# A change to a kernel

A Trainium2 kernel in raw Bass. Each change is traced through the code before it is run; then its result is given, and at the end why.

## The inputs

From the reference program:

~~~python
D_MODEL = 1024
BATCH = 1
SEQ = 512
DEPTH = 2
CHUNK = 64
MEM_LEN = 256
EPS = 1e-6
SC_DIM = 512
SC_WIDTH = 3
SSM_HEADS = 16
SSM_HEAD_DIM = 64
SSM_INNER = SSM_HEADS * SSM_HEAD_DIM
SSM_GROUPS = 2
SSM_STATE = 128
SSM_CONV = 4
SSM_CONV_DIM = SSM_INNER + 2 * SSM_GROUPS * SSM_STATE
GDN_HEADS = 8
GDN_DK = 128
GDN_DV = 128
GDN_CONV = 4
GDN_QK = GDN_HEADS * GDN_DK
GDN_V = GDN_HEADS * GDN_DV
SB_HEADS = 8
SB_HEAD_DIM = 64
SB_DIM = SB_HEADS * SB_HEAD_DIM
SB_BLOCK = 128
XA_HEADS = 4
XA_HEAD_DIM = D_MODEL // XA_HEADS
MOE_GROUPS = 4
MOE_EXPERTS_PER_GROUP = 8
MOE_EXPERTS = MOE_GROUPS * MOE_EXPERTS_PER_GROUP
MOE_TOPK = 2
MOE_FF = 512
MOE_BLOCK = 128
EVEN_SPLITS = (SC_DIM, 2 * SC_DIM, 3 * SC_DIM, 3 * SC_DIM + SSM_INNER, 3 * SC_DIM + SSM_INNER + SSM_CONV_DIM)
EVEN_IN = 3 * SC_DIM + SSM_INNER + SSM_CONV_DIM + SSM_HEADS
EVEN_MIX = SC_DIM + SSM_INNER
GDN_QKV = 2 * GDN_QK + GDN_V
ODD_IN = GDN_QKV + GDN_V + 2 * GDN_HEADS + 3 * SB_DIM
~~~

The reference program's inputs, by name, type and shape:

~~~text
x: float32 [1, 512, 1024]
mem: float32 [1, 256, 1024]
mem_norm: float32 [1024]
final_norm: float32 [1024]
norm_mix: float32 [2, 1024]
norm_xa: float32 [2, 1024]
norm_ffn: float32 [2, 1024]
xa_wq: float32 [2, 1024, 1024]
xa_wk: float32 [2, 1024, 1024]
xa_wv: float32 [2, 1024, 1024]
xa_wo: float32 [2, 1024, 1024]
moe_w_group: float32 [2, 1024, 4]
moe_b_group: float32 [2, 4]
moe_w_expert: float32 [2, 1024, 32]
moe_b_expert: float32 [2, 32]
moe_w_gate: float32 [2, 32, 1024, 512]
moe_w_up: float32 [2, 32, 1024, 512]
moe_w_down: float32 [2, 32, 512, 1024]
ev_w_in: float32 [1, 1024, 4112]
ev_sc_conv: float32 [1, 3, 512]
ev_ssm_conv_w: float32 [1, 4, 1536]
ev_ssm_conv_b: float32 [1, 1536]
ev_ssm_dt_bias: float32 [1, 16]
ev_ssm_a_log: float32 [1, 16]
ev_ssm_d: float32 [1, 16]
ev_ssm_norm: float32 [1, 1024]
ev_w_out: float32 [1, 1536, 1024]
od_w_in: float32 [1, 1024, 5648]
od_gdn_conv: float32 [1, 4, 3072]
od_gdn_dt_bias: float32 [1, 8]
od_gdn_a_log: float32 [1, 8]
od_gdn_norm: float32 [1, 128]
od_w_out: float32 [1, 1536, 1024]
~~~

## The kernel

This version passes the check below. Parts that the changes do not touch are left out, as marked.

~~~python
from contextlib import ExitStack
import numpy as np
import concourse.bass as bass
from concourse import mybir
F32, I32 = mybir.dt.float32, mybir.dt.int32
ALU = mybir.AluOpType
ACT = mybir.ActivationFunctionType
AX = mybir.AxisListType
P = 128
D = 1024
KD = D // P
SEQ = 512
NT = SEQ // P
MEM = 256
# ... lines 15 to 17 left out
SSM_H, SSM_P, SSM_G, SSM_N = 16, 64, 2, 128
SSM_INNER = SSM_H * SSM_P
XBC = SSM_INNER + 2 * SSM_G * SSM_N
GH, GDK = 8, 128
SBH, SBD = 8, 64
XH = 4
NE, NG, EPG = 32, 4, 8
# ... lines 25 to 27 left out
PAIRS = NE // 2
WSLOTS = 6
BLK = 4096
# ... lines 31 to 55 left out
    at, parts, where = 0, [], {}
# ... lines 57 to 81 left out
    cols["w_dt"] = weight_tiles(i["ev_w_in"][0][:, dt0:dt0 + SSM_H])
# ... lines 83 to 96 left out
class Ring:
    def __init__(self, banks, full, free):
        self.banks, self.full, self.free = banks, full, free
        self.filled = self.emptied = 0
    def fill(self):
        n = self.filled
        self.filled += 1
        return self.banks[n % len(self.banks)], n + 1
    def empty(self):
        n = self.emptied
        self.emptied += 1
        return self.banks[n % len(self.banks)], n + 1
    def all(self):
        return self.stored(self.filled)
    def stored(self, n):
        return n + len(self.banks)
class Links:
    def __init__(self, eng, sem):
        self.eng, self.sem, self.n = eng, sem, 0
# ... lines 116 to 120 left out
class Weights:
    def __init__(self, slots, full, free):
        self.slots, self.full, self.free = slots, full, free
        self.loaded = self.taken = self.owed = 0
    def first(self, mm):
        if self.owed:
            mm.then_inc(self.free, self.owed)
            self.owed = 0
    def load(self):
        n = self.loaded
        self.loaded += 1
        return self.slots[n % len(self.slots)], self.full[n % len(self.slots)], n + 1
    def take(self):
        n = self.taken
        self.taken += 1
        return self.slots[n % len(self.slots)], self.full[n % len(self.slots)], 16 * (n // len(self.slots) + 1)
class Core:
    def __init__(self, nc, ctx, aps, consts, small):
# ... lines 139 to 145 left out
        self.arena = sb("arena", 20992)
# ... lines 147 to 149 left out
        self.A = Ring(self.banks[:4], self.sem("act_bank_full"), self.sem("act_bank_free"))
        self.R = Ring(self.banks[4:], self.sem("dve_bank_full"), self.sem("dve_bank_free"))
        slots = [self.wring[:, i * BLK:(i + 1) * BLK] for i in range(WSLOTS)]
        self.W = self.W6 = Weights(slots, [self.sem(f"weights_full{i}") for i in range(WSLOTS)],
                                   self.sem("weights_free"))
        self.handed_back = []
        self.stage_ends = self.sem("stage_ends")
    def sem(self, name):
        if name not in self.sems:
            self.sems[name] = self.ctx.enter_context(self.nc.semaphore(name))
        return self.sems[name]
# ... lines 161 to 164 left out
    def c(self, name):
        at, n = self.cwhere[name]
        return self.constbuf[:, at:at + n]
    def s(self, name):
        at, n = self.swhere[name]
        return self.smallbuf[:, at:at + n]
    def at(self, off, n, **dims):
        v = self.arena[:, off:off + n]
        if dims:
            names = list(dims)
            v = v.rearrange(f"p ({' '.join(names)} x) -> p {' '.join(names)} x", **dims)
        return v
# ... lines 177 to 181 left out
    def __init__(self, k, src, n, gain, dst, keep=None, ready=None):
        self.k, self.src, self.n, self.gain, self.dst, self.keep, self.ready = k, src, n, gain, dst, keep, ready
# ... lines 184 to 187 left out
        self.junk = k.at(JUNK0, D)
# ... lines 189 to 239 left out
class MemoryRows:
    R_JOBS = 2 * NM
# ... lines 242 to 245 left out
        self.loaded, m0 = k.reserve("mem_loaded", 16)
        self.norm = Norm(k, lambda i: self.mem[:, i, :], NM, k.s("g_mem"), self.memT, ready=(self.loaded, m0 + 16))
    def load(self, pool, *free):
        pool.wait_ge(*free)
        pool.dma_start(self.mem, self.k.dram["mem"][0].rearrange("(j p) d -> p j d", p=P)).then_inc(self.loaded, 16)
class CrossAttention:
    def __init__(self, k, l):
        self.k, self.l = k, l
        self.uT = k.at(0, 4096, k=KD)
# ... lines 255 to 267 left out
    def loads(self):
        d, l = self.k.dram, self.l
        for w in ("xa_wk", "xa_wq", "xa_wv"):
            for n in range(2):
                yield d[w][l][:, n * 512:(n + 1) * 512].rearrange("(k p) n -> p k n", p=P)
        for j in range(2):
            yield d["xa_wo"][l][j * 512:(j + 1) * 512, :].rearrange("(k p) n -> p k n", p=P)
    def sp(self, sp):
# ... lines 276 to 364 left out
    def act(self, act):
        k = self.k
        self.norm.act(act)
        for n in range(2):
            for pair in range(2):
# ... lines 370 to 372 left out
                act.activation(self.kT[:, m:m + 2, :], bank.rearrange("p (a t) -> p a t", a=2),
                               ACT.Copy).then_inc(k.A.free, 1)
        for m in range(KD):
            bank, full = k.A.empty()
            act.wait_ge(k.A.full, full)
            act.activation(self.qT[:, m, :], bank, ACT.Copy,
                           scale=(D // XH) ** -0.5).then_inc(k.A.free, 1)
        for i in range(NT):
            for hp in range(2):
                bank, full = k.A.empty()
                act.wait_ge(self.mx, self.mx0 + 2 * i + hp + 1)
                for s in range(2):
                    hh = 2 * hp + s
                    ins = act.activation(self.prob[:, i, hh, :], bank[:, s * MEM:(s + 1) * MEM], ACT.Exp,
                                         bias=self.neg[:, 4 * i + hh:4 * i + hh + 1],
                                         accum_out=self.sum[:, 4 * i + hh:4 * i + hh + 1])
                ins.then_inc(k.A.free, 1)
        for n in range(2):
            for j in range(NM):
                bank, full = k.A.empty()
                act.wait_ge(k.A.full, full)
                act.activation(self.v[:, j, n * 512:(n + 1) * 512], bank,
                               ACT.Copy).then_inc(k.A.free, 1)
        for t in range(KD):
            bank, full = k.A.empty()
            act.wait_ge(k.A.full, full)
            act.activation(self.oT[:, t, :], bank, ACT.Copy).then_inc(k.A.free, 1)
    def dve(self, dve):
        k = self.k
        self.norm.dve(dve)
        first = self.a0 + 12
# ... lines 404 to 413 left out
        for hh in range(XH):
            for j in range(NM):
                bank, full = k.R.empty()
                dve.wait_ge(k.R.full, full)
                if hh >= 2:
                    dve.wait_ge(k.A.full, first + 12 + 2 * (hh - 2) + 2)
                dve.tensor_copy(self.pT[:, hh % 2, j, :], bank).then_inc(k.R.free, 1)
        add_rows(k, dve)
    def normalise(self, dve, i):
        k = self.k
        dve.wait_ge(k.A.free, k.A.stored(self.a0 + 12 + 2 * i + 2))
# ... lines 425 to 429 left out
    A_JOBS, R_JOBS, W_BLOCKS = 4 + 4 + 8 + 8 + 8, 2 * NT + 8 + 8, 8
def load_weights(k, sp, blocks):
    for src in blocks:
        slot, full, free = k.W.load()
        sp.wait_ge(k.W.free, free)
# ... lines 435 to 440 stand in the diff
        pe.wait_ge(full, got)
    for i in range(NT):
        for n in range(2):
            bank, free = k.R.fill()
# ... lines 445 to 455 left out
def add_rows(k, dve, between=None):
    for i in range(NT):
        for n in range(2):
# ... lines 459 to 461 left out
            dve.tensor_tensor(hs, hs, bank, ALU.add).then_inc(k.R.free, 1)
        if between and i == NT // 2 - 1:
            between(dve)
class PairSignals:
    def __init__(self, k, name):
        s = lambda what: k.sem(f"{name}_{what}")
        self.chosen = s("chosen")
        self.gated = s("gated")
# ... lines 470 to 477 left out
        self.silu = s("silu")
# ... lines 479 to 483 left out
class Moe:
    DVE_STEPS = 1
    def __init__(self, k, l):
        self.k, self.l = k, l
        self.uT = k.at(0, 4096, k=KD)
        self.xn = k.at(4096, 4096, i=NT)
        self.norm = Norm(k, lambda i: k.h[:, i, :], NT, k.s(f"g_ffn{l}"), self.uT, keep=self.xn)
        self.S = k.at(8192, 512, i=NT)
# ... lines 492 to 507 left out
        self.more_done = k.sem(f"more{l}_done")
        self.more_w = k.sem(f"more{l}_weights_full")
        self.npass = k.npass
    A_JOBS, R_JOBS, W_BLOCKS = 0, 2 * NT + 2, 6 * PAIRS
# ... lines 512 to 518 left out
    def sp(self, sp):
        k = self.k
        n0 = k.W.loaded
        with sp.Fori(0, PAIRS) as pair:
            for j, src in enumerate(self.pair_blocks(pair)):
                slot = k.W.slots[(n0 + j) % WSLOTS]
# ... lines 525 to 528 left out
        self.w0 = n0
        def again(g, pair):
            sp.wait_ge(self.more.sc_added, 8 * g + 2)
            for j, src in enumerate(self.pair_blocks(pair)):
                slot = k.W.slots[(n0 + j) % WSLOTS]
# ... lines 534 to 536 left out
    def further(self, eng, body, before=None, after=None):
# ... lines 538 to 548 left out
    def choose(self, dve, sg, g, b, pair, alone=False):
# ... lines 550 to 553 left out
        slots = self.S.rearrange("p i (e s) -> p i e s", e=2)
# ... lines 555 to 593 left out
    def gate_up(self, pe, sg, g, wait, w, alone=False, free_first=False):
# ... lines 595 to 610 left out
    def down(self, pe, sg, g, wait, w, alone=False):
# ... lines 612 to 655 left out
    def silu(self, act, sg, g, alone=False):
# ... lines 657 to 686 left out
        bank, free = k.R.fill()
# ... lines 688 to 695 left out
        bank, free = k.R.fill()
# ... lines 697 to 764 left out
        k, at, out = self.k, self.tmp, {}
# ... lines 766 to 809 left out
    def route(self, dve):
        k, t, link = self.k, self.route_tiles(), self.k.dlink
        logits = t["logits"]
        bank, full = k.R.empty()
# ... lines 814 to 841 left out
        def by_group(dst, v):
            ins = None
            for g in range(NG):
                ins = dve.tensor_tensor(dst[:, :, g * EPG:(g + 1) * EPG], v,
# ... lines 846 to 853 left out
        bank, full = k.R.empty()
# ... lines 855 to 865 left out
        dve.tensor_scalar(self.npass[:, self.l:self.l + 1], t["np"], 1.0, None, ALU.add).then_inc(self.passes, 1)
        dve.sem_inc(k.R.free, 1)
    def dve(self, dve):
# ... lines 869 to 894 left out
        self.further(dve, again, after=lambda: dve.drain().then_inc(self.more_done, 1))
    def pool(self, pool):
        pass
class Store:
    A_JOBS = R_JOBS = W_BLOCKS = 0
    def __init__(self, k):
        self.k = k
        self.sq, self.ms, self.rt = k.sem("final_sums"), k.sem("final_means"), k.sem("final_roots")
        self.rows, self.out, self.gain = k.sem("final_rows"), k.sem("out_stored"), k.sem("final_gain")
# ... lines 904 to 907 left out
    def sp(self, sp):
        k = self.k
        for i in range(NT):
            sp.wait_ge(self.rows, i + 1)
            sp.dma_start(k.dram["out"][0][i * P:(i + 1) * P, :], k.at(8192, NT * D, i=NT)[:, i, :]).then_inc(self.out, 16)
        sp.wait_ge(self.out, 16 * NT)
    def act(self, act):
        k = self.k
        for i in range(NT):
            if i:
                act.wait_ge(self.sq, i)
            act.activation(k.at(0, D), k.h[:, i, :], ACT.Square, accum_out=k.stat[:, i:i + 1]).then_inc(self.sq, 1)
        act.wait_ge(self.ms, 1)
        act.activation(k.stat[:, 8:12], k.stat[:, 4:8], ACT.Sqrt).then_inc(self.rt, 1)
    def dve(self, dve):
        k = self.k
        dve.wait_ge(self.sq, NT)
        dve.tensor_scalar(k.stat[:, 4:8], k.stat[:, 0:4], 1.0 / D, EPS, ALU.mult, ALU.add).then_inc(self.ms, 1)
# ... lines 926 to 928 left out
        for i in range(NT):
            dve.scalar_tensor_tensor(k.at(8192, NT * D, i=NT)[:, i, :], k.h[:, i, :], k.stat[:, 12 + i:13 + i],
                                     self.g, ALU.mult, ALU.mult).then_inc(self.rows, 1)
# ... lines 932 to 939 stand in the diff
        self.uT = k.at(0, 4096, k=KD)
        self.mixT = k.at(4096, 6144, k=MIXT)
        self.norm = Norm(k, lambda i: k.h[:, i, :], NT, k.s("g_mix0"), self.uT)
        self.memory = MemoryRows(k)
        self.xs = k.at(10240, 4096, i=NT)
# ... lines 945 to 949 left out
        self.xpad = k.at(6144, 2 * 516, b=2)
        self.acc = k.at(7176, 1024, b=2)
# ... lines 952 to 956 left out
        self.E = k.at(7168, 1024, b=2)
        self.cb = k.at(8192, 256, g=SSM_G)
        self.off = [k.at(8448, 512), k.at(20480, 512)]
        small = lambda j: k.at(9344 + 64 * j, 64, i=NT)
        (self.dt, self.adt, self.cum, self.ecum, self.tot, self.etot, self.toend, self.dte, self.t0,
# ... lines 962 to 969 stand in the diff
        self.dt_first = s("exponents_ready")
        self.cexp = s("cum_exp")
# ... lines 972 to 978 stand in the diff
            yield d["ev_w_in"][0][:, c * 512:(c + 1) * 512].rearrange("(k p) n -> p k n", p=P)
# ... lines 980 to 986 stand in the diff
        upper = k.c("upper").unsqueeze(1).broadcast_to([P, 4, P])
        for i in range(NT):
            if i:
                pool.wait_ge(k.R.full, self.chunk_r(i))
            xs = self.xs[:, i, :].rearrange("p (h d) -> p h d", h=SSM_H)
# ... lines 992 to 998 stand in the diff
            segment(1)
            pool.tensor_tensor(self.xdt.rearrange("p (h d) -> p h d", h=SSM_H), xs, spread(self.dt[:, i, :], SSM_P),
                               ALU.mult).then_inc(self.x_ready, 1)
            pool.tensor_tensor(self.xde.rearrange("p (h d) -> p h d", h=SSM_H), xs, spread(self.dte[:, i, :], SSM_P),
                               ALU.mult).then_inc(self.x_ready, 1)
            pool.wait_ge(self.x_ready, 3 * i + 2)
            pool.tensor_tensor(xs, xs, spread(k.s("d_skip"), SSM_P), ALU.mult).then_inc(self.x_ready, 1)
            segment(2)
            segment(3)
        self.memory.load(pool, k.R.free, k.R.stored(self.r0 + self.R_JOBS - 8 - MemoryRows.R_JOBS))
    def chunk_r(self, i):
        return self.r0 + 8 + 8 + 10 + 2 + 3 * i + 2 * max(i - 1, 0) + 2 * min(i, NT - 1)
# ... lines 1011 to 1016 stand in the diff
            pe.wait_ge(ring.free, free)
            for c in range(KD):
                mm = pe.matmul(bank, w[:, c, m * P:(m + 1) * P], self.uT[:, c, :], start=c == 0, stop=c == KD - 1)
                k.W.first(mm)
            mm.then_inc(ring.full, 1)
        def block():
            w, full, got = k.W.take()
            pe.wait_ge(full, got)
            return w.rearrange("p (k n) -> p k n", k=KD)
# ... lines 1026 to 1031 left out
        def turned(m):
            pe.wait_ge(self.silu, m + 1)
            bank, free = k.R.fill()
            pe.wait_ge(k.R.free, free)
            src = self.sil[:, m % 2, :] if m < 8 else self.bc[:, m - 8, :]
# ... lines 1037 to 1064 stand in the diff
            pe.wait_ge(k.R.free, free)
            pe.wait_ge(self.silu, 12)
            for g in range(SSM_G):
# ... lines 1068 to 1087 left out
            if i:
                pe.wait_ge(self.state_ready, 2 * i)
                for g in range(SSM_G):
                    bank, free = k.R.fill()
# ... lines 1092 to 1097 stand in the diff
            diagonal(bank, 0)
            segment(2)
# ... lines 1100 to 1105 stand in the diff
            mm = diagonal(bank, 3)
            mm.then_inc(k.R.full, 1)
            if i < NT - 1:
                for g in range(SSM_G):
                    bank, free = k.R.fill()
# ... lines 1111 to 1126 stand in the diff
            for half in range(2):
                bank, free = k.R.fill()
                pe.wait_ge(k.R.free, free)
                for a in range(4):
                    c = 4 * half + a
                    mm = pe.transpose(bank[:, a * P:(a + 1) * P], self.xs[:, i, c * P:(c + 1) * P], k.c("ident"))
                    k.W.first(mm)
# ... lines 1134 to 1139 stand in the diff
        for m in range(4):
            bank, full = k.A.empty()
            act.wait_ge(k.A.full, full)
            if m >= 2:
                act.wait_ge(k.R.free, k.R.stored(self.r0 + 8 + 2 * (m - 2) + 1))
            act.activation(self.cg[:, m % 2, :], bank, ACT.Copy).then_inc(k.A.free, 1)
        w, b = k.s("ssm_conv"), k.s("ssm_convb")
# ... lines 1147 to 1157 stand in the diff
                act.wait_ge(self.silu, m - 1)
            act.activation(self.xpad[:, m % 2, 3:3 + SEQ], bank, ACT.Copy)
            act.activation(self.acc[:, m % 2, :], bank, ACT.Identity, bias=b[:, m:m + 1],
                           scale=w[:, 4 * m + 3:4 * m + 4]).then_inc(k.A.free, 1)
# ... lines 1162 to 1199 stand in the diff
        link = k.dlink
        self.norm.dve(dve)
        w = k.s("sc_conv")
        dve.memset(self.pad3[:, :, 0:2], 0.0).then_inc(self.pads, 1)
        dve.memset(self.xpad[:, :, 0:3], 0.0).then_inc(self.pads, 1)
        dve.wait_ge(self.pads, 2)
        for m in range(4):
# ... lines 1207 to 1209 left out
            dve.wait_ge(k.A.free, k.A.stored(self.a0 + m + 1))
            dve.tensor_tensor(self.pad3[:, b, 2:2 + SEQ], self.cg[:, b, :], bank, ALU.mult).then_inc(k.R.free, 1)
            dve.wait_ge(k.R.free, k.R.stored(k.R.emptied))
# ... lines 1213 to 1220 left out
        def store(m):
            bank, full = k.R.empty()
# ... lines 1223 to 1239 stand in the diff
        dve.tensor_tensor(self.dt, bank[:, 0:64].rearrange("p (i h) -> p i h", i=NT), bias,
                          ALU.add).then_inc(k.R.free, 1)
        dve.wait_ge(k.R.free, k.R.stored(k.R.emptied))
        dve.sem_inc(self.dte_in, 1)
        dve.wait_ge(self.dte_out, 4)
# ... lines 1245 to 1261 stand in the diff
                              ALU.mult).then_inc(k.R.free, 1)
# ... lines 1263 to 1269 stand in the diff
            weigh(0)
            weigh(1)
            if i:
                for g in range(SSM_G):
                    bank, full = k.R.empty()
                    dve.wait_ge(k.R.full, full)
                    dve.tensor_tensor(self.off[g].rearrange("p (h d) -> p h d", h=8),
                                      bank.rearrange("p (h d) -> p h d", h=8),
                                      spread(self.ecum[:, i, 8 * g:8 * g + 8], SSM_P), ALU.mult).then_inc(k.R.free, 1)
                dve.wait_ge(k.R.free, k.R.stored(k.R.emptied))
# ... lines 1280 to 1282 left out
            for g in range(SSM_G):
                xs = self.xs[:, i, g * 512:(g + 1) * 512]
# ... lines 1285 to 1288 left out
                dve.tensor_tensor(xs, xs, bank, ALU.add).then_inc(k.R.free, 1)
            if i < NT - 1:
                for g in range(SSM_G):
# ... lines 1292 to 1297 left out
                    if i:
                        dve.tensor_tensor(st, st, bank, ALU.add).then_inc(k.R.free, 1)
                    else:
                        dve.tensor_copy(st, bank).then_inc(k.R.free, 1)
# ... lines 1302 to 1311 stand in the diff
        dve.wait_ge(self.roots, 1)
        link(dve.reciprocal(k.stat[:, 32:40], k.stat[:, 24:32]))
        for i in range(NT):
            y = self.xs[:, i, :].rearrange("p (g d) -> p g d", g=2)
# ... lines 1316 to 1324 left out
def softplus_tail(act, x, src, done, base):
    act.activation(x, src, ACT.Abs).then_inc(done, 1)
    act.wait_ge(done, base + 1)
    act.activation(x, x, ACT.Exp, scale=-1.0).then_inc(done, 1)
    act.wait_ge(done, base + 2)
    act.activation(x, x, ACT.Ln, bias=1.0).then_inc(done, 1)
# ... lines 1331 to 1347 left out
def half_turns():
# ... lines 1349 to 1372 left out
    a.extend(("gate", i) for i in range(NT))
    r.extend(("gated", i) for i in range(NT))
    return a, r
class Odd:
# ... lines 1377 to 1383 stand in the diff
        self.k = k
        self.uT = k.at(0, 4096, k=KD)
        self.mixT = k.at(4096, 6144, k=MIXT)
        self.norm = Norm(k, lambda i: k.h[:, i, :], NT, k.s("g_mix1"), self.uT)
# ... lines 1388 to 1393 left out
        self.xpad = k.at(18432, 2 * 516, b=2)
        self.acc = k.at(19464, 1024, b=2)
# ... lines 1396 to 1400 left out
        self.g, self.beta, self.egl, self.etot = per(0), per(1), per(2), per(3)
        tmp = lambda j: k.at(8192 + 32 * j, 32, i=NT)
        self.araw, self.braw, self.t0, self.cum, self.ebeta, self.den = [tmp(j) for j in range(6)]
        self.ea = k.at(8192 + 32 * 6, GH)
# ... lines 1405 to 1407 left out
        s = lambda n: k.sem(f"gdn_{n}")
        self.pads, self.conv, self.silu = s("pads"), s("convolved"), s("silu")
        self.gin, self.gout, self.gready, self.cin = s("gates_in"), s("gates_out"), s("decays_ready"), s("cum_in")
        self.squares, self.ssum, self.means, self.roots, self.recip, self.scaled = (
            s("squares"), s("square_sums"), s("means"), s("roots"), s("reciprocals"), s("scaled"))
# ... lines 1413 to 1416 left out
        t = lambda n: k.sem(f"stick_{n}")
        self.sa, self.se, self.ssp, self.sw, self.swm = (
            t("sizes"), t("softplus"), t("softplus_masked"), t("weights"), t("weights_masked"))
    def loads(self):
        w = self.k.dram["od_w_in"][0]
        cols = []
        for hf in range(2):
            cols += [512 * hf, 1024 + 512 * hf, 2048 + 512 * hf, 3072 + 512 * hf]
        base = 4 * GH * GDK + 2 * GH
        cols += [base, base + 512, base + 1024]
        for c in cols:
            yield w[:, c:c + 512].rearrange("(k p) n -> p k n", p=P)
# ... lines 1429 to 1447 stand in the diff
        return self.r0 + 10 + hf * self.R_HALF + self.R_TURNS.index(key)
    def stored_a(self, hf, *key):
        return self.k.A.stored(self.A(hf, *key) + 1)
    def stored_r(self, hf, *key):
        return self.k.R.stored(self.R(hf, *key) + 1)
    def buffers(self, c):
        if c % 2 == 0:
            return self.b
        slot = self.k.W6.slots[self.w0 % WSLOTS].rearrange("p (j h t) -> p j h t", j=8, h=4)
        return [slot[:, j, :, :] for j in range(8)]
    def stick_buffers(self):
# ... lines 1459 to 1473 stand in the diff
        wab = k.s("w_ab").rearrange("p (k n) -> p k n", k=KD)
        for i in range(NT):
            for c in range(KD):
                mm = pe.matmul(bank[:, i * 16:(i + 1) * 16], self.uT[:, c, i * P:(i + 1) * P], wab[:, c, :],
                               start=c == 0, stop=c == KD - 1)
        mm.then_inc(k.R.full, 1)
        bank, free = k.R.fill()
# ... lines 1481 to 1484 left out
        pe.matmul(bank[:, 32:64], k.c("ones"), g, start=True, stop=True).then_inc(k.R.full, 1)
# ... lines 1486 to 1491 left out
        pe.drain().then_inc(k.W.free, k.W.owed)
        k.W = k.W6
    def block(self, pe):
        w, full, got = self.k.W.take()
        pe.wait_ge(full, got)
        return w.rearrange("p (k n) -> p k n", k=KD)
    def columns(self, pe, w, m):
        k = self.k
        bank, free = k.A.fill()
# ... lines 1501 to 1507 left out
        bank, free = k.A.fill()
# ... lines 1509 to 1515 left out
        bank, free = ring.fill()
# ... lines 1517 to 1520 left out
    def pe_project(self, pe, hf):
        k = self.k
        def turned(t):
            pe.wait_ge(self.silu, 12 * hf + t + 1)
# ... lines 1525 to 1621 left out
        at = sum(self.width(j) for j in range(kt))
# ... lines 1623 to 1679 left out
        act.activation(self.ebeta, self.braw, ACT.Exp, scale=-1.0).then_inc(self.gout, 1)
# ... lines 1681 to 1690 left out
    def act_project(self, act, hf):
# ... lines 1692 to 1694 left out
        def silu(t):
# ... lines 1696 to 1722 left out
        bank, full = k.A.empty()
# ... lines 1724 to 1756 left out
    def act_stick(self, act):
# ... lines 1758 to 1772 left out
        r0 = self.r0 + 10 + 2 * self.R_HALF
        sps, lgs = self.stick_buffers()
        def softplus(hh):
# ... lines 1776 to 1779 left out
            for j, kt in enumerate(reversed(range(NT))):
                act.wait_ge(self.sa, 4 * hh + j + 1)
                sp = self.span(sps[hh % 2], kt)
                act.activation(sp, sp, ACT.Exp, scale=-1.0).then_inc(self.se, 1)
            for j, kt in enumerate(reversed(range(NT))):
                act.wait_ge(self.se, 8 * hh + j + 1)
                sp = self.span(sps[hh % 2], kt)
# ... lines 1787 to 1798 left out
    def dve(self, dve):
        k, link = self.k, self.k.dlink
        self.norm.dve(dve)
        bank, full = k.R.empty()
# ... lines 1803 to 1811 left out
        ea = self.ea.unsqueeze(1).broadcast_to([P, NT, GH])
# ... lines 1813 to 1815 left out
        bank, full = k.R.empty()
# ... lines 1817 to 1830 left out
    def dve_project(self, dve, hf):
        k, link = self.k, self.k.dlink
# ... lines 1833 to 1835 left out
        def store(t):
            bank, full = k.R.empty()
            dve.wait_ge(k.R.full, full)
            dst = (self.qtok, self.ktok, self.vtok)[t // 4]
            dve.tensor_copy(dst[:, :, (t % 4) * P:(t % 4 + 1) * P],
                            bank.rearrange("p (i f) -> p i f", i=NT)).then_inc(k.R.free, 1)
        for t in range(12):
            dve.wait_ge(k.A.free, self.stored_a(hf, "column", t))
            tile = 8 * (t // 4) + 4 * hf + t % 4
            for j in range(3):
                ins = dve.scalar_tensor_tensor(self.acc[:, t % 2, :], self.xpad[:, t % 2, j:j + SEQ],
# ... lines 1847 to 1870 left out
        k, n, b, link = self.k, 4 * hf + c, self.buffers(c), self.k.dlink
# ... lines 1872 to 1896 left out
        k, n, b, link, state = self.k, 4 * hf + c, self.buffers(c), self.k.dlink, self.state
# ... lines 1898 to 1925 left out
        k, link = self.k, self.k.dlink
# ... lines 1927 to 1938 left out
    def dve_stick(self, dve):
        k, link = self.k, self.k.dlink
        mask = k.c("supper")
        sps, lgs = self.stick_buffers()
        a0 = self.a0 + 2 * self.A_HALF + 12
        def sizes(hh):
            for j, kt in enumerate(reversed(range(NT))):
                dve.wait_ge(k.A.free, k.A.stored(a0 + 4 * hh + max(hh - 2, 0) + j + 1))
                sp, lt = self.span(sps[hh % 2], kt), self.span(lgs[hh % 3], kt)
                dve.scalar_tensor_tensor(sp, lt, -1.0, lt, ALU.mult, ALU.max).then_inc(self.sa, 1)
        def softplus(hh):
            for j, kt in enumerate(reversed(range(NT))):
                dve.wait_ge(self.se, 8 * hh + 4 + j + 1)
                sp, lt = self.span(sps[hh % 2], kt), self.span(lgs[hh % 3], kt)
# ... lines 1953 to 1970 left out
    def pool(self, pool):
        k = self.k
        for hf in range(2):
            xs = ((self.qtok, k.stat[:, 16:32]), (self.ktok, k.stat[:, 32:48]))
# ... lines 1975 to 1998 left out
    def square(self, pool, n, x):
        if n >= 2:
            pool.wait_ge(self.ssum, n - 1)
        pool.tensor_tensor(self.sqr[:, n % 2, :], x, x, ALU.mult).then_inc(self.squares, 1)
# ... lines 2003 to 2012 left out
            pool.tensor_tensor(b[0], over_heads(k.c("upper")), g, ALU.mult).then_inc(self.seg, 1)
# ... lines 2014 to 2051 left out
def build_program(nc, dram, consts, small, which=STAGES):
    with ExitStack() as ctx:
        k = Core(nc, ctx, dram, consts, small)
        k.stat = ctx.enter_context(nc.sbuf_tensor("stat", [P, 64], F32))[:, :]
# ... lines 2056 to 2066 left out
        block = ctx.enter_context(nc.Block())
# ... lines 2068 to 2135 left out
~~~

## The check

Each version is built for the chip and then run in the instruction-level simulator with its race detector on. The run must end, and the outputs must be finite and agree with the reference within bounds. A version can fail by a data race, a semaphore race, a deadlock, NaN or inf, wrong values, a read of memory that it has not written, or a refusal by the build. The simulator fills memory that was never written with NaN and refuses most reads of bytes that still belong to an earlier tile.

## Change 1, to the kernel above

~~~diff
--- before.py
+++ after.py
@@ -435,6 +435,20 @@
         if k.handed_back:
             sp.wait_ge(*k.handed_back.pop(0))
         sp.dma_start(slot.rearrange("p (k n) -> p k n", k=src.shape[1]), src).then_inc(full, 16)
+def own_ring(k, name, w0, places):
+    slots = [k.W6.slots[(w0 + at) % WSLOTS] for at in places]
+    return Weights(slots, [k.sem(f"{name}_weights_full{j}") for j in range(len(slots))], k.sem(f"{name}_weights_free"))
+def load_own_ring(k, sp, name, w0, places, blocks, place0_free):
+    own = own_ring(k, name, w0, places)
+    for n, src in enumerate(blocks):
+        slot, full, free = own.load()
+        if n < len(places):
+            sp.wait_ge(k.W6.free, w0 + places[n] + 1)
+        else:
+            sp.wait_ge(own.free, free)
+        sp.dma_start(slot.rearrange("p (k n) -> p k n", k=src.shape[1]), src).then_inc(full, 16)
+    last = {places[n % len(places)]: n for n in range(own.loaded)}
+    k.handed_back = [place0_free] + [(own.free, last[at] + 1 + len(places)) for at in range(1, WSLOTS)]
 def project_rows(k, pe, tiles, between=None):
     blocks = [k.W.take() for _ in range(len(tiles) // 4)]
     for _, full, got in blocks:
@@ -932,8 +946,9 @@
     def pe(self, pe):
         pass
 class Even:
-    W_BLOCKS = 11
-    A_JOBS = 4 + 12 + 16 + 8
+    W_BLOCKS = 0
+    PLACES = (5, 1, 2, 3, 4)
+    A_JOBS = 4 + 12 + NT * 6
     R_JOBS = 8 + 8 + 10 + 1 + 1 + (3 * NT + 2 * (NT - 1) + 2 * (NT - 1)) + 8 + 8 + MemoryRows.R_JOBS
     def __init__(self, k):
         self.k = k
@@ -962,8 +977,6 @@
          self.t1) = [small(j) for j in range(10)]
         self.ea = k.at(9984, 16)
         self.gsum = k.at(10000, 8)
-        self.zs = k.at(18432, 2048, b=2)
-        self.junk = k.at(17408, 512)
         s = lambda n: k.sem(f"ssd_{n}")
         self.pads, self.conv, self.silu = s("pads"), s("convolved"), s("silu")
         self.dte_in, self.dte_out, self.dt_ready = s("softplus_in"), s("softplus_out"), s("decay_ready")
@@ -972,7 +985,7 @@
         self.g_ready, self.w_ready, self.x_ready = s("segments_in"), s("weights_ready"), s("x_scaled")
         self.gated, self.sums, self.roots, self.normed = s("gated"), s("sums"), s("roots"), s("normed")
         self.state_ready = s("state_ready")
-        self.sq_free = s("means")
+        self.sq_free, self.z_ready = s("means"), s("z_ready")
     def loads(self):
         d = self.k.dram
         for c in (1, 2, 0, 5, 6, 7, 3, 4):
@@ -980,7 +993,11 @@
         for j in range(3):
             yield d["ev_w_out"][0][j * 512:(j + 1) * 512, :].rearrange("(k p) n -> p k n", p=P)
     def sp(self, sp):
-        load_weights(self.k, sp, self.loads())
+        load_own_ring(self.k, sp, "even", self.w0, self.PLACES, self.loads(), (self.sums, 2 * NT))
+    def z(self, i):
+        return self.k.W6.slots[self.w0 % WSLOTS][:, i * D:(i + 1) * D]
+    def segment_turn(self, n):
+        return self.a0 + 16 + 6 * (n // 4) + (0, 1, 3, 4)[n % 4]
     def pool(self, pool):
         k = self.k
         pool.wait_ge(self.dt_ready, 1)
@@ -992,7 +1009,7 @@
             def segment(hb):
                 n = 4 * i + hb
                 if n >= 2:
-                    pool.wait_ge(k.A.full, self.a0 + 16 + n - 2 + 1)
+                    pool.wait_ge(k.A.full, self.segment_turn(n - 2) + 1)
                 pool.tensor_tensor(self.G[:, n % 2, :].rearrange("p (h t) -> p h t", h=4), upper,
                                    spread(self.adt[:, i, 4 * hb:4 * hb + 4], P), ALU.mult).then_inc(self.g_ready, 1)
             segment(0)
@@ -1011,6 +1028,8 @@
     def pe(self, pe):
         k = self.k
         self.norm.pe(pe)
+        k.W = own_ring(k, "even", self.w0, self.PLACES)
+        pe.sem_inc(k.W.free, len(self.PLACES))
         pe.wait_ge(k.R.free, k.R.all())
         def project(ring, w, m):
             bank, free = ring.fill()
@@ -1037,28 +1056,38 @@
             for i in range(NT):
                 mm = pe.transpose(bank[:, i * P:(i + 1) * P], src[:, i * P:(i + 1) * P], k.c("ident"))
             mm.then_inc(k.R.full, 1)
+        bank, free = k.R.fill()
+        pe.wait_ge(k.R.free, free)
+        wdt = k.s("w_dt").rearrange("p (k n) -> p k n", k=KD)
+        for i in range(NT):
+            for c in range(KD):
+                mm = pe.matmul(bank[:, i * SSM_H:(i + 1) * SSM_H], self.uT[:, c, i * P:(i + 1) * P], wdt[:, c, :],
+                               start=c == 0, stop=c == KD - 1)
+        mm.then_inc(k.R.full, 1)
         for m in range(12):
             if m % 4 == 0:
                 w = block()
             project(k.A, w, m % 4)
+            if m == 1:
+                bank, free = k.R.fill()
+                pe.wait_ge(k.R.free, free)
+                pe.wait_ge(self.dt_first, 1)
+                adt = self.adt.rearrange("p i h -> p (i h)")
+                pe.matmul(bank[:, 0:64], k.c("upper"), adt, start=True, stop=True)
+                pe.matmul(bank[:, 64:128], k.c("ones"), adt, start=True, stop=True).then_inc(k.R.full, 1)
             if m % 4 == 3:
                 k.W.owed += 1
             if 2 <= m:
                 turned(m - 2)
-        bank, free = k.R.fill()
-        pe.wait_ge(k.R.free, free)
-        wdt = k.s("w_dt").rearrange("p (k n) -> p k n", k=KD)
-        for i in range(NT):
+        wz = [block(), block()]
+        def z_rows(i, n):
+            bank, free = k.A.fill()
+            pe.wait_ge(k.A.free, free)
             for c in range(KD):
-                mm = pe.matmul(bank[:, i * SSM_H:(i + 1) * SSM_H], self.uT[:, c, i * P:(i + 1) * P], wdt[:, c, :],
-                               start=c == 0, stop=c == KD - 1)
-        mm.then_inc(k.R.full, 1)
-        bank, free = k.R.fill()
-        pe.wait_ge(k.R.free, free)
-        pe.wait_ge(self.dt_first, 1)
-        adt = self.adt.rearrange("p i h -> p (i h)")
-        pe.matmul(bank[:, 0:64], k.c("upper"), adt, start=True, stop=True)
-        pe.matmul(bank[:, 64:128], k.c("ones"), adt, start=True, stop=True).then_inc(k.R.full, 1)
+                mm = pe.matmul(bank, self.uT[:, c, i * P:(i + 1) * P], wz[n][:, c, :], start=c == 0,
+                               stop=c == KD - 1)
+                k.W.first(mm)
+            mm.then_inc(k.A.full, 1)
         for i in range(NT):
             tok = slice(i * P, (i + 1) * P)
             bank, free = k.R.fill()
@@ -1092,6 +1121,7 @@
                     pe.wait_ge(k.R.free, free)
                     pe.matmul(bank, self.bc[:, 2 + g, tok], self.state[:, g, :], start=True,
                               stop=True).then_inc(k.R.full, 1)
+            z_rows(i, 0)
             pe.wait_ge(self.x_ready, 3 * i + 2)
             bank, free = k.R.fill()
             pe.wait_ge(k.R.free, free)
@@ -1100,6 +1130,7 @@
             mm = diagonal(bank, 1)
             mm.then_inc(k.R.full, 1)
             segment(3)
+            z_rows(i, 1)
             bank, free = k.R.fill()
             pe.wait_ge(k.R.free, free)
             diagonal(bank, 2)
@@ -1111,16 +1142,6 @@
                     pe.wait_ge(k.R.free, free)
                     pe.matmul(bank, self.btok[:, i, g, :], self.xde[:, g * 512:(g + 1) * 512], start=True,
                               stop=True).then_inc(k.R.full, 1)
-        wz = [block(), block()]
-        for i in range(NT):
-            for n in range(2):
-                bank, free = k.A.fill()
-                pe.wait_ge(k.A.free, free)
-                for c in range(KD):
-                    mm = pe.matmul(bank, self.uT[:, c, i * P:(i + 1) * P], wz[n][:, c, :], start=c == 0,
-                                   stop=c == KD - 1)
-                    k.W.first(mm)
-                mm.then_inc(k.A.full, 1)
         k.W.owed += 2
         for i in range(NT):
             pe.wait_ge(self.normed, i + 1)
@@ -1134,6 +1155,8 @@
                 mm.then_inc(k.R.full, 1)
         pe.wait_ge(k.R.free, k.R.all())
         project_rows(k, pe, [self.mixT[:, c, :] for c in range(MIXT)], self.memory.norm.pe)
+        pe.drain().then_inc(k.W.free, k.W.owed)
+        k.W = k.W6
     def act(self, act):
         k = self.k
         self.norm.act(act)
@@ -1147,11 +1170,20 @@
         def silu(m):
             act.wait_ge(self.conv, m + 1)
             if 2 <= m < 10:
-                act.wait_ge(k.R.full, self.r0 + 16 + m - 2 + 1)
+                act.wait_ge(k.R.full, self.r0 + 18 + m - 2 + 1)
             dst = self.sil[:, m % 2, :] if m < 8 else self.bc[:, m - 8, :]
             act.activation(dst, self.acc[:, m % 2, :], ACT.Silu).then_inc(self.silu, 1)
+        act.activation(self.ea, k.s("a_log"), ACT.Exp).then_inc(self.dte_out, 1)
+        act.wait_ge(self.dte_in, 1)
+        softplus_tail(act, self.t0, self.dt, self.dte_out, 1)
         act.wait_ge(self.pads, 2)
         for m in range(12):
+            if m == 3:
+                act.wait_ge(self.cexp, 1)
+                act.activation(self.ecum, self.cum, ACT.Exp).then_inc(self.dte_out, 1)
+                act.activation(self.etot, self.tot, ACT.Exp).then_inc(self.dte_out, 1)
+                act.wait_ge(self.cexp, 2)
+                act.activation(self.toend, self.t1, ACT.Exp).then_inc(self.dte_out, 1)
             bank, full = k.A.empty()
             act.wait_ge(k.A.full, full)
             if m >= 2:
@@ -1162,38 +1194,34 @@
             if m:
                 silu(m - 1)
         silu(11)
-        act.activation(self.ea, k.s("a_log"), ACT.Exp).then_inc(self.dte_out, 1)
-        act.wait_ge(self.dte_in, 1)
-        softplus_tail(act, self.t0, self.dt, self.dte_out, 1)
-        act.wait_ge(self.cexp, 1)
-        act.activation(self.ecum, self.cum, ACT.Exp).then_inc(self.dte_out, 1)
-        act.activation(self.etot, self.tot, ACT.Exp).then_inc(self.dte_out, 1)
-        act.wait_ge(self.cexp, 2)
-        act.activation(self.toend, self.t1, ACT.Exp).then_inc(self.dte_out, 1)
-        for n in range(4 * NT):
+        def z_rows(i, n):
             bank, full = k.A.empty()
             act.wait_ge(k.A.full, full)
-            act.activation(self.E[:, n % 2, :], bank, ACT.Exp).then_inc(k.A.free, 1)
-        for i in range(NT):
-            for n in range(2):
+            act.activation(self.z(i)[:, n * 512:(n + 1) * 512], bank, ACT.Copy).then_inc(k.A.free, 1)
+        def gate(i):
+            act.wait_ge(k.A.free, k.A.stored(k.A.emptied))
+            act.activation(self.z(i), self.z(i), ACT.Silu).then_inc(self.z_ready, 1)
+        for i in range(NT):
+            if i == NT - 1:
+                for j in range(i):
+                    gate(j)
+            for hb in range(4):
                 bank, full = k.A.empty()
                 act.wait_ge(k.A.full, full)
-                if n == 0:
-                    act.wait_ge(self.gated, max(i - 1, 0) + 1)
-                act.activation(self.zs[:, i % 2, n * 512:(n + 1) * 512], bank, ACT.Silu).then_inc(k.A.free, 1)
-            if i:
-                self.square(act, i - 1)
-        self.square(act, NT - 1)
+                act.activation(self.E[:, hb % 2, :], bank, ACT.Exp).then_inc(k.A.free, 1)
+                if hb % 2:
+                    z_rows(i, hb // 2)
+        gate(NT - 1)
+        for i in range(NT):
+            self.square(act, i)
         act.wait_ge(self.sq_free, 1)
         act.activation(k.stat[:, 24:32], k.stat[:, 16:24], ACT.Sqrt).then_inc(self.roots, 1)
         self.memory.norm.act(act)
     def square(self, act, i):
         k = self.k
-        act.wait_ge(self.gated, i + 2)
+        act.wait_ge(self.gated, i + 1)
         for g in range(SSM_G):
-            if 2 * i + g:
-                act.wait_ge(self.sums, 2 * i + g)
-            act.activation(self.junk, self.xs[:, i, g * 512:(g + 1) * 512], ACT.Square,
+            act.activation(self.z(i)[:, g * 512:(g + 1) * 512], self.xs[:, i, g * 512:(g + 1) * 512], ACT.Square,
                            accum_out=self.gsum[:, 2 * i + g:2 * i + g + 1]).then_inc(self.sums, 1)
     def dve(self, dve):
         k = self.k
@@ -1223,17 +1251,6 @@
             dve.wait_ge(k.R.full, full)
             dst = self.xs[:, :, m * P:(m + 1) * P] if m < 8 else self.btok[:, :, m - 8, :]
             dve.tensor_copy(dst, bank.rearrange("p (i f) -> p i f", i=NT)).then_inc(k.R.free, 1)
-        for m in range(12):
-            dve.wait_ge(k.A.free, k.A.stored(self.a0 + 4 + m + 1))
-            for j in range(3):
-                ins = dve.scalar_tensor_tensor(self.acc[:, m % 2, :], self.xpad[:, m % 2, j:j + SEQ],
-                                               w[:, 4 * m + j:4 * m + j + 1], self.acc[:, m % 2, :], ALU.mult, ALU.add)
-                if j < 2:
-                    link(ins)
-                else:
-                    ins.then_inc(self.conv, 1)
-            if m >= 2:
-                store(m - 2)
         bank, full = k.R.empty()
         dve.wait_ge(k.R.full, full)
         bias = k.s("dt_bias").unsqueeze(1).broadcast_to([P, NT, SSM_H])
@@ -1245,17 +1262,36 @@
         link(dve.scalar_tensor_tensor(self.dt, self.dt, 0.0, self.t0, ALU.max, ALU.add))
         ea = self.ea.unsqueeze(1).broadcast_to([P, NT, SSM_H])
         dve.scalar_tensor_tensor(self.adt, self.dt, -1.0, ea, ALU.mult, ALU.mult).then_inc(self.dt_first, 1)
-        bank, full = k.R.empty()
-        dve.wait_ge(k.R.full, full)
-        link(dve.tensor_copy(self.cum, bank[:, 0:64].rearrange("p (i h) -> p i h", i=NT)))
-        dve.tensor_copy(self.tot, bank[:, 64:128].rearrange("p (i h) -> p i h", i=NT)).then_inc(k.R.free, 1)
-        dve.wait_ge(k.R.free, k.R.stored(k.R.emptied))
-        link(dve.tensor_tensor(self.t1, self.tot, self.cum, ALU.subtract))
-        dve.sem_inc(self.cexp, 2)
-        dve.wait_ge(self.dte_out, 7)
-        dve.tensor_tensor(self.dte, self.dt, self.toend, ALU.mult).then_inc(self.dt_ready, 1)
+        for m in range(12):
+            dve.wait_ge(k.A.free, k.A.stored(self.a0 + 4 + m + 1))
+            for j in range(3):
+                ins = dve.scalar_tensor_tensor(self.acc[:, m % 2, :], self.xpad[:, m % 2, j:j + SEQ],
+                                               w[:, 4 * m + j:4 * m + j + 1], self.acc[:, m % 2, :], ALU.mult, ALU.add)
+                if j < 2:
+                    link(ins)
+                else:
+                    ins.then_inc(self.conv, 1)
+            if m == 1:
+                bank, full = k.R.empty()
+                dve.wait_ge(k.R.full, full)
+                link(dve.tensor_copy(self.cum, bank[:, 0:64].rearrange("p (i h) -> p i h", i=NT)))
+                dve.tensor_copy(self.tot, bank[:, 64:128].rearrange("p (i h) -> p i h", i=NT)).then_inc(k.R.free, 1)
+                dve.wait_ge(k.R.free, k.R.stored(k.R.emptied))
+                link(dve.tensor_tensor(self.t1, self.tot, self.cum, ALU.subtract))
+                dve.sem_inc(self.cexp, 2)
+            if m == 4:
+                dve.wait_ge(self.dte_out, 7)
+                dve.tensor_tensor(self.dte, self.dt, self.toend, ALU.mult).then_inc(self.dt_ready, 1)
+            if m >= 2:
+                store(m - 2)
         upper = k.c("upper").unsqueeze(1).broadcast_to([P, SSM_G, P])
-        for i in range(NT):
+        def gate(i):
+            dve.wait_ge(self.z_ready, i + 1)
+            dve.tensor_tensor(self.xs[:, i, :], self.xs[:, i, :], self.z(i), ALU.mult).then_inc(self.gated, 1)
+        for i in range(NT):
+            if i == NT - 1:
+                for j in range(i):
+                    gate(j)
             bank, full = k.R.empty()
             dve.wait_ge(k.R.full, full)
             dve.tensor_tensor(self.cb, bank[:, 0:256].rearrange("p (g t) -> p g t", g=2), upper,
@@ -1263,7 +1299,7 @@
             dve.wait_ge(k.R.free, k.R.stored(k.R.emptied))
             def weigh(hb):
                 n = 4 * i + hb
-                dve.wait_ge(k.A.free, k.A.stored(self.a0 + 16 + n + 1))
+                dve.wait_ge(k.A.free, k.A.stored(self.segment_turn(n) + 1))
                 e = self.E[:, n % 2, :].rearrange("p (h t) -> p h t", h=4)
                 cb = self.cb[:, hb // 2, :].unsqueeze(1).broadcast_to([P, 4, P])
                 dve.tensor_tensor(e, e, cb, ALU.mult).then_inc(self.w_ready, 1)
@@ -1302,10 +1338,7 @@
                 dve.wait_ge(k.R.free, k.R.stored(k.R.emptied))
                 dve.sem_inc(self.state_ready, 2)
         dve.wait_ge(k.R.free, k.R.stored(k.R.emptied))
-        dve.sem_inc(self.gated, 1)
-        for i in range(NT):
-            dve.wait_ge(k.A.free, k.A.stored(self.a0 + 32 + 2 * i + 2))
-            dve.tensor_tensor(self.xs[:, i, :], self.xs[:, i, :], self.zs[:, i % 2, :], ALU.mult).then_inc(self.gated, 1)
+        gate(NT - 1)
         dve.wait_ge(self.sums, 2 * NT)
         dve.tensor_scalar(k.stat[:, 16:24], self.gsum, SSM_G / SSM_INNER, EPS, ALU.mult,
                           ALU.add).then_inc(self.sq_free, 1)
@@ -1377,7 +1410,7 @@
     A_TURNS, R_TURNS = half_turns()
     A_HALF, R_HALF = len(A_TURNS), len(R_TURNS)
     W_BLOCKS = 0
-    SLOT_AT = (1, 3, 4, 5, 2)
+    PLACES = (1, 3, 4, 5, 2)
     A_JOBS = 2 * A_HALF + 12 + 8 * 5
     R_JOBS = 8 + 2 + 2 * R_HALF + 32 + 8 + MemoryRows.R_JOBS
     def __init__(self, k):
@@ -1429,19 +1462,8 @@
         for j in range(3):
             yield self.k.dram["od_w_out"][0][j * 512:(j + 1) * 512, :].rearrange("(k p) n -> p k n", p=P)
     def sp(self, sp):
-        k = self.k
-        k.W = self.slots()
-        for n, src in enumerate(self.loads()):
-            slot, full, free = k.W.load()
-            if n < len(self.SLOT_AT):
-                sp.wait_ge(k.W6.free, self.w0 + self.SLOT_AT[n] + 1)
-            else:
-                sp.wait_ge(k.W.free, free)
-            sp.dma_start(slot.rearrange("p (k n) -> p k n", k=src.shape[1]), src).then_inc(full, 16)
-        last = {self.SLOT_AT[n % len(self.SLOT_AT)]: n for n in range(k.W.loaded)}
-        k.handed_back = [(k.A.free, k.A.stored(self.a0 + self.A_JOBS))]
-        k.handed_back += [(k.W.free, last[at] + 1 + len(self.SLOT_AT)) for at in range(1, WSLOTS)]
-        k.W = k.W6
+        load_own_ring(self.k, sp, "odd", self.w0, self.PLACES, self.loads(),
+                      (self.k.A.free, self.k.A.stored(self.a0 + self.A_JOBS)))
     def A(self, hf, *key):
         return self.a0 + hf * self.A_HALF + self.A_TURNS.index(key)
     def R(self, hf, *key):
@@ -1459,15 +1481,11 @@
         k = self.k
         slot = k.W6.slots[self.w0 % WSLOTS]
         return [k.at(16384, 1280), slot[:, 0:1280]], [k.at(17664, 1280), k.at(18944, 1280), slot[:, 1280:2560]]
-    def slots(self):
-        k = self.k
-        slots = [k.W6.slots[(self.w0 + at) % WSLOTS] for at in self.SLOT_AT]
-        return Weights(slots, [k.sem(f"odd_weights_full{j}") for j in range(len(slots))], k.sem("odd_weights_free"))
     def pe(self, pe):
         k = self.k
         self.norm.pe(pe)
-        k.W = self.slots()
-        pe.sem_inc(k.W.free, len(self.SLOT_AT))
+        k.W = own_ring(k, "odd", self.w0, self.PLACES)
+        pe.sem_inc(k.W.free, len(self.PLACES))
         pe.wait_ge(k.R.free, k.R.all())
         bank, free = k.R.fill()
         pe.wait_ge(k.R.free, free)
~~~

### Trace

1. Hunks in order.
- `own_ring` / `load_own_ring`: a five-slot weight ring over the slots of `k.W6`, with new semaphores, and a `handed_back` list.
- `Even` constants: `W_BLOCKS = 0`, `PLACES`, `A_JOBS = 4 + 12 + NT * 6`; `zs` and `junk` removed; `z_ready` added.
- `sp`, `z`, `segment_turn`: the loader, z held in the slot at place 0, turn arithmetic for ring A.
- `pool`: only the G reuse wait is renumbered.
- `pe`: own ring; dt matmul moved before the 12 conv columns; cum matmul at `m == 1`; z matmuls inside the chunks; drain at the end.
- `act`: softplus before the conv loop, exps at `m == 3`, z copies in the chunks, gates, squares into z.
- `dve`: dt before the conv loop, cum at `m == 1`, `dte` with `dt_ready` at `m == 4`, gates on xs.
- `Odd`: uses the shared helpers.

2. Own ring counts. There are 11 blocks over places 5,1,2,3,4, so `last` = {5:10, 1:6, 2:7, 3:8, 4:9}. The free count starts at 5 by `pe.sem_inc(k.W.free, len(self.PLACES))`. Block 5 waits for 6, which is block 0 handed back; block 10 waits for 11, block 5 handed back. Place 5 is returned at 10+1+5 = 16 = 5+11. The final drain pays the remaining `owed`. Place 0 is returned at `sums` 8, after the last square, whose output is z(i). CrossAttention loads 8 blocks, so all six `handed_back` entries are popped. The counts agree. The line that assigns `w0` to Even is left out; Odd already uses that attribute.

3. Ring A order. PE per chunk: segments 0 and 1 (their calls are in left-out lines), `z_rows(i, 0)`, `segment(2)`, `segment(3)`, `z_rows(i, 1)`. ACT drains E, E, z, E, E, z. `segment_turn` gives offsets 0, 1, 3, 4. For n=0 it is a0+16; for n=6, a0+16+6+3; for n=15, a0+16+18+4. DVE's `weigh` and Pool's reuse wait use the same numbers. The total is 4+12+24 = 40, as `A_JOBS` says.

4. Ring R order. The first 8 jobs are the norm's and the next 8 belong to the short conv, so dt is r0+16, cum r0+17 and the turns begin at r0+18. ACT's silu(2) now waits for r0+18+0+1, the completion of turn 0. DVE empties dt, then cum at `m == 1`, then store(0) at `m == 2`; PE fills in that order. `chunk_r` still begins at r0+28.

5. Does the early dt path deadlock? PE fills dt, then at `m == 1` waits for `dt_first`. DVE gives that after `dte_out` 4, which ACT reaches with one exp and three softplus steps before its conv loop, after `dte_in`. ACT at `m == 3` waits for `cexp` 2, sent by DVE at `m == 1` after the cum bank. DVE at `m == 4` waits for `dte_out` 7 = 1+3+2+1, reached by ACT at `m == 3`. Nothing there needs a later step of its own waiter, so there is no cycle.

6. What did the old place of `dt_ready` order? The removed DVE lines ran all 12 conv trips with store(0) to store(9), then dt, cum, and last `dve.tensor_tensor(self.dte, self.dt, self.toend, ALU.mult).then_inc(self.dt_ready, 1)`. Waits such as `dve.wait_ge(k.R.free, k.R.stored(k.R.emptied))` lay between, so the signal also said that the copies into xs had finished. The new line stands at `if m == 4:`, before `store(m - 2)` of that trip. When `dt_ready` becomes 1, DVE has issued only store(0) and store(1), the first 256 of 1024 columns of each `xs[:, i, :]`.

7. Does Pool hold back by another wait? Its code is `pool.wait_ge(self.dt_ready, 1)`, then for i=0:
- `if i: pool.wait_ge(k.R.full, self.chunk_r(i))` is skipped.
- segment(0) and segment(1) have n = 0 and 1, so `if n >= 2` is skipped; they read `adt` and constants and write G.
- `pool.tensor_tensor(self.xdt..., xs, spread(self.dt[:, i, :], SSM_P), ...)` reads all 1024 columns of `xs[:, 0, :]`.

The diff hunk shows `segment` up to `segment(0)`, and the page resumes at `segment(1)`, so no left-out line fits between. No wait covers store(2) to store(7).

8. Run it. DVE at m=4 sets `dt_ready`, then issues store(2), which writes columns 256 to 383. Store(7) comes at m=9, after five more conv trips of three `scalar_tensor_tensor` each, gated by PE and ACT. Pool needs two 512-wide multiplies before it reads columns 256 to 1023. The engines run independently and meet only through semaphores, as the Trainium skill's big-picture page says. Pool's read and DVE's `tensor_copy` into `self.xs[:, :, m * P:(m + 1) * P]` are therefore unordered. After `x_ready` 2, Pool even multiplies xs in place by `d_skip`, against the same stores. These are read/write and write/write races on SBUF.

9. Could PE order Pool indirectly? PE waits for `x_ready` only in the chunk, after all turns; Pool waits on nothing from PE for n < 2. The first Pool wait on PE is segment(2), after the faulty accesses. The race stays open.

10. Remaining places. The DVE gates at i=3 multiply xs[0..2] after chunk 2's `R.free` wait, and wait for `z_ready` 1 to 3, sent by ACT before chunk 3's exps; ACT's gates wait only for its own copies, through `A.free`. z(i) of 1024 columns times 4 fits the 4096 slot. `square(i)` waits for `gated` i+1, so z has been read before it is overwritten. E shares bytes with xpad and acc; PE waits for `silu` 12 at the chunk start, but the segment calls are in left-out lines, so their place after it cannot be seen. Whether the small tiles at 9344 to 10008 meet short-conv buffers, now that they are written earlier, depends on left-out addresses.

11. Weighing. The counts, rings and waits of the new scheme agree. The early `dt_ready` dropped the only order between DVE's stores of xs and Pool's first read, with no dependence on hidden lines. Pool would also take in stale or unwritten columns, but the unordered access comes first. The expected report is a data race on xs between Pool's chunk-0 scaling and DVE's stores of columns 256 and up.

Verdict before the run: it fails with a data race (chance of passing: 4 in 100).

### Result

The version failed with a data race.

~~~text
RaceCondition: Single-core race (core 0)
READ(arena) without proper synchronization with prior op WRITE(arena) which is DVE instruction #61, but this READ is only synchronized with DVE instructions through #60.
Prior Instruction I-7733 : DVE TensorCopy wait:S[dve_bank_full]>=21 out=[dt.float32@arena_set+10496:[[20992, 128], [1024, 4], [1, 128]]] in=[dt.float32@bank4_set:[[512, 128], [1, 512]]]  update:S[dve_bank_free]++1
Current Instruction I-380 :  PL TensorTensor out=[dt.float32@arena_set+18432:[[20992, 128], [1, 1024]]] in=[dt.float32@arena_set+10240:[[20992, 128], [1, 1024]], dt.float32@arena_set+9344:[[20992, 128], [1, 16], [0, 64]]] op=AluOpType.mult  update:S[ssd_x_scaled]++1
~~~

## Trying a fix

Steps 6 to 8 found this fault. The write at 10496 is store(2), waiting for full count 21; the read from 10240 into 18432 is Pool's xdt multiply. Pool must wait until store(7), job r0+25, is counted in R.free; the early signal can stay.

~~~diff
--- before.py
+++ after.py
@@ -1002,4 +1002,5 @@
         k = self.k
         pool.wait_ge(self.dt_ready, 1)
+        pool.wait_ge(k.R.free, k.R.stored(self.r0 + 18 + 8))
         upper = k.c("upper").unsqueeze(1).broadcast_to([P, 4, P])
         for i in range(NT):
~~~

Turn m is ring R job r0+18+m, so stored(r0+26) covers store(7) and every column of xs. PE turns and DVE stores need nothing from Pool, so no cycle arises. Waiting before the segments also holds G and xdt back until the turns that read sil have finished, should those buffers share bytes. The remaining risk is an overlap in left-out addresses, or a second fault in the chunks that this race hid. Chance of passing: 83 in 100.

The patched version failed with a data race.

~~~text
RaceCondition: Single-core race (core 0)
WRITE(arena) without proper synchronization with prior op WRITE(arena) which is Pool instruction #6, but this WRITE is only synchronized with Pool instructions through #4.
Prior Instruction I-379 :  PL TensorTensor wait:S[dve_bank_free]>=30 out=[dt.float32@arena_set+6144:[[20992, 128], [1, 512]]] in=[dt.float32@consts_set+128:[[1743, 128], [0, 4], [1, 128]], dt.float32@arena_set+9408:[[20992, 128], [1, 4], [0, 128]]] op=AluOpType.mult  update:S[ssd_segments_in]++1
Current Instruction I-6333 : ACT Activation wait:S[ssd_silu]>=9 out=[dt.float32@arena_set+6147:[[20992, 128], [1, 512]]] in=[dt.float32@bank2_set:[[512, 128], [1, 512]], 0, 1, 0] func=ActivationFunctionType.Copy 
~~~

### A second try, on top of the first

The first fault is gone, and a second one that it hid now shows. The prior write at 6144 is Pool's segment(0) into G, behind the new wait for 30. The current write at 6147, behind silu 9, is ACT's copy for m = 10 into xpad[:, 0, 3:]. So G lies on xpad, which k.at(6144, 2 * 516, b=2) puts at 6144 to 7175. The first wait ends with store(7), inside trip m = 9, while columns 10 and 11 still use xpad. Before the change dt_ready followed all 12 trips and covered this too. Pool must also wait until DVE has read xpad for the last time, which is conv 12. DVE waits for A.free of each column first, so conv 12 also covers ACT's copies. The wait for store(7) stays for xs.

~~~diff
--- before.py
+++ after.py
@@ -1003,4 +1003,5 @@
         pool.wait_ge(self.dt_ready, 1)
         pool.wait_ge(k.R.free, k.R.stored(self.r0 + 18 + 8))
+        pool.wait_ge(self.conv, 12)
         upper = k.c("upper").unsqueeze(1).broadcast_to([P, 4, P])
         for i in range(NT):
~~~

DVE raises conv once per trip, so 12 follows the last read of both halves of xpad, and both G tiles are written later. The conv trips need nothing from Pool, so no cycle arises. E and cb also overlap acc, but PE's wait for silu 12 orders them. What remains is an alias in left-out lines, or a fault in the z and gate steps that has not been reached yet. Chance of passing: 82 in 100.

The patched version passed the check.

The run confirms that the two waits together end both reported races; neither run tests the `conv` wait alone, and the patched version was not run on a chip. The patch cures the fault and gives up the overlap of Pool's chunk-0 work with conv trips m = 5 to 11, which the early `dt_ready` had opened; the early dt path of the other engines stays. The last forecast's "PE's wait for silu 12 orders them" is shown for cb; for E it guesses at left-out segment calls.

## Why change 1 failed

In the kernel before the change, `dt_ready` came after all 12 conv trips, after store(9) and after `dve.wait_ge(k.R.free, k.R.stored(k.R.emptied))`. That one signal protected both Pool's read of xs and its first write of G.

The rule comes from the Trainium skill's big-picture page: engines run in parallel, meet only through semaphores, and unsynced access to the same memory is a real hazard. A chip could read stale columns too; not run.

The second fault has the same rule with another object. A buffer that takes over the bytes of an earlier one may be written only after the last use of the earlier one, whichever engine makes that use. G and xpad have no data in common, so no wait for data orders Pool's write of G after the last use of xpad; even the wait for the xs stores ends inside trip m = 9. Only the late signal gave that order, and moving it removed it as well.

The trace in hindsight. The forecast before the change was run was right. Steps 6 to 8 decided it and hold. The first reported pair is the one that step 8 expected.

Step 7 let the G writes pass without asking whose bytes they take. The first repair's run answered that: they lie on xpad, and a second order had been lost there. Step 11 spoke of one dropped order, that of the xs stores, where there were two, so its sentence that the waits of the new scheme agree does not hold for Pool's G writes. Step 10's doubts about E and the small tiles rested on left-out lines; the patched version keeps those lines and passed, which settles them for that version and the checker only. Step 11's stale or unwritten columns were not run.

To carry over. When a signal is moved earlier within an engine's stream, list every write and every read that used to precede it, those of buffers whose bytes are reused included, and check, for each engine waiting on it, that another wait still covers the accesses it relies on.
